# A change to a kernel

A Trainium2 kernel in raw Bass. Each change is traced through the code before it is run; then its result is given, and at the end why.

## The inputs

From the reference program:

~~~python
D_MODEL = 1024
BATCH = 1
SEQ = 1024
DEPTH = 1
DEC_BATCH = 8
DEC_SEQ = 8
PAST_LEN = 4096
PAGE_SIZE = 128
N_META = 16
BLOCK = 128
META_PAD = BLOCK - N_META
A_HEADS = 4
A_DK = 128
A_DV = 128
A_KW = A_HEADS * A_DK
A_VW = A_HEADS * A_DV
A_CONV = 4
A_CONV_CH = 2 * A_KW + A_VW
A_CHUNK = 64
B_HEADS = 8
B_KV_HEADS = 2
B_GROUP = B_HEADS // B_KV_HEADS
B_HD = 64
WINDOW = 128
C_CH = 512
C_CONV = 31
N_BRANCH = 3
BRANCH_W = 512
N_GROUPS = 4
EXP_PER_GROUP = 4
N_EXPERTS = N_GROUPS * EXP_PER_GROUP
TOP_K_IN_GROUP = 2
D_EXPERT = 256
EPS = 1e-6
SPLIT_SIZES = (A_KW, A_KW, A_VW, A_VW, A_HEADS, A_HEADS,
               B_HEADS * B_HD, B_KV_HEADS * B_HD, B_KV_HEADS * B_HD,
               2 * C_CH, N_BRANCH * D_MODEL)
IN_W = sum(SPLIT_SIZES)
kernel_name = 'hybrid_gdn_swa_conformer_hmoe_step'
~~~

## The kernel

This version passes the check below. Parts that the changes do not touch are left out, as marked.

~~~python
import numpy as np
# ... lines 2 to 7 stand in the diff
P = 128
D = 1024
KD = D // P
SEQ, NS, TS, NM = 1024, 8, 8, 16
S = NS * TS
TOK = S + SEQ
ALL = TOK + NM
NT = 1 + SEQ // P
H, DK = 4, 128
CONV, QKV = 4, 3 * H * DK
HB, KVH, HD = 8, 2, 64
W = 128
CC, CT = 512, 31
NG, EPG, E, F = 4, 4, 16, 256
# ... lines 22 to 28 left out
CH = 368
CHS = [(0, CH), (CH, CH), (2 * CH, CH)]
CHP = [(0, CH), (CH, CH), (2 * CH, TOK - 2 * CH)]
EXS, EXP_ = NS * (CONV - 1 + TS), CONV - 1 + NM + SEQ
# ... lines 33 to 35 left out
CI = 0
CU = CI + P
CN = CU + 2 * P
CS = CN + 2 * P
CSS = CS + 2 * P
CL = CSS + 2 * P
CQ = CL + 7 * P
C1 = CQ + NS + 1
# ... lines 44 to 50 stand in the diff
    c = np.zeros((P, NCST), np.float32)
    c[:, CI:CU] = np.eye(P)
    for n, seq in enumerate((seq0, np.zeros(P, int))):
        same = seq[:, None] == seq[None, :]
        upto = same & (i[:, None] <= i[None, :])
        c[:, CU + n * P:CU + (n + 1) * P] = upto
# ... lines 57 to 62 left out
    c[:, CQ:C1] = seq0[:, None] == np.arange(NS + 1)[None, :]
    c[:, C1:CB] = 1.0
    d = i[:, None] + P - np.arange(2 * P)[None, :]
    c[:, CB:CM] = np.where((d >= 0) & (d < W), 0, NEG)
    t = (i % TS)[:, None]
    j = np.arange(W + NM + TS)[None, :]
# ... lines 69 to 75 stand in the diff
        self.sem, self.names, self.next = sem, names.split(), 0
    def __call__(self, name):
        assert self.names[self.next % len(self.names)] == name, (name, self.names, self.next)
        self.next += 1
        return self.sem, 1
    def at(self, n, name):
        return self.sem, n * len(self.names) + (self.names.index(name) + 1)
def wait(e, value):
    sem, v = value
    if not isinstance(v, int) or v > 0:
# ... lines 86 to 103 stand in the diff
    def sem(name):
# ... lines 105 to 111 stand in the diff
    qw = small("qw", 1)
    eps = small("eps", 2)
    sink = small("sink", HB)
    sinkr = small("sinkr", 1)
    alog = small("alog", H)
    dtb = small("dtb", H)
# ... lines 118 to 125 left out
    R1 = up(cursor[0])
    R2 = R1 + KD * ALL
    R3 = R2 + 12 * ALL
    R4, R5, R6 = R3 + 4 * TOK, R3 + 8 * TOK, R3 + 12 * TOK
    RW = R3 + 16 * TOK
    hT = place("hT", R1, KD, ALL)
# ... lines 132 to 145 left out
    at = place("at", R3 + 4 * D, NAT)
# ... lines 147 to 192 left out
    gs = place("gs", RW + 6 * KD * P, 2, CH)
    gm = place("gm", RW + 6 * KD * P + 2 * CH, 2, CH)
    wo = place("wo", RW, KD, D)
    x2 = place("x2", R3, NT, D)
    wr = place("wr", RW + 8 * D, KD, NG + E)
    mst = place("mst", R2 + KD * TOK, KD, P)
# ... lines 199 to 205 stand in the diff
    esel = place("esel", RC + 144, NT, EPG)
    ra = place("ra", RC + 184, NT, E)
    rb = place("rb", RC + 328, NT, EPG)
    rc = place("rc", RC + 368, NT, EPG)
    rd = place("rd", RC + 408, NT, EPG)
# ... lines 211 to 220 stand in the diff
    w_in = A["w_in"][0]
    s_small, s_wat, s_out = sem("small_loaded"), sem("wat_loaded"), sem("outputs_written")
    s_hist, s_x, s_x0 = sem("hist_loaded"), sem("x_loaded"), sem("x0_loaded")
    s_w = [sem(f"w_slot{k}_loaded") for k in range(4)]
# ... lines 225 to 232 stand in the diff
    st = {}
    def steps(key, pe="", act="", dve="", pool=""):
        st[key] = tuple(Steps(sem(f"{key}_{n}"), s) if s else None
                        for n, s in (("pe", pe), ("act", act), ("dve", dve), ("pool", pool)))
    steps("pre", pe="hist", act="histT chistT", dve="vec")
    steps("A1", pe="tr proj", act="sq std", dve="rs h hTt", pool="hT")
# ... lines 239 to 244 left out
    steps("rows", pe="q u", act="q", dve="u")
    steps("l2", pe="ss", act="sq std", dve="norm")
    steps("at", pe="sc trm tra trb pv oT", act="exp PTa oT", dve="sc max den PTm PTb o", pool="q")
    steps("sa", pe="kT sc tr pv oT", act="kT exp PT", dve="qs sc max den o oT")
    steps("gd", pe="G kkpq kv At D1 " + " ".join(f"W{l} X{l}" for l in range(1, 7)) + " u v2 o dS",
          act="eG dec D1 " + " ".join(f"W{l}" for l in range(1, 7)) + " nw o",
          dve="cols arg At PT2 kq A D1 " + "B1 B2 X1 B3 X2 B4 X3 B5 X4 B6 X5 X6" + " vn S",
# ... lines 252 to 261 stand in the diff
        e.drain().then_inc(s_end, 1)
        e.wait_ge(s_end, 4 * k)
    def tile_cols(t):
        return bass.ds(S + P * (t - 1), P) if not isinstance(t, int) else slice(S + P * (t - 1), S + P * t)
    def ds(start, n):
        return slice(start, start + n) if isinstance(start, int) else bass.ds(start, n)
    def b3(ap, n):
        return ap.unsqueeze(2).to_broadcast([ap.shape[0], ap.shape[1], n])
    def b2(ap, n):
        return ap.unsqueeze(1).to_broadcast([ap.shape[0], n, ap.shape[1]])
    block = nc.Block()
    block.__enter__()
    @block.sync
    def _(sp):
        def load(dst, src, s):
            sp.dma_start(dst, src).then_inc(s, 16)
        def store(dst, src):
# ... lines 279 to 285 stand in the diff
        load(nrow[KD + 1:KD + 2, HD:P], A["swa_q_norm_w"], s_small)
        load(n2w[:], A["norm2_w"][0].rearrange("(p k) -> p k", k=KD), s_small)
        load(sink[:], A["swa_sinks"][0].partition_broadcast(P), s_small)
        load(alog[:], A["gdn_a_log"][0].partition_broadcast(P), s_small)
        load(dtb[:], A["gdn_dt_bias"][0].partition_broadcast(P), s_small)
        load(kw[:], A["swa_k_norm_w"][0].partition_broadcast(P), s_small)
# ... lines 292 to 294 left out
        sp.wait_ge(s_init, 1)
# ... lines 296 to 310 left out
        with sp.Fori(1, NT) as t:
            sp.wait_ge(*st["A1"][2].at(t - 1, "h"))
# ... lines 313 to 315 left out
        sp.wait_ge(*st["pre"][1].at(0, "chistT"))
        for k in range(4):
            load_w(ds(P * k, P), k)
        with sp.Fori(1, 3) as i:
            for k in range(4):
                sp.wait_ge(*st["bq"][0].at(i * 4 + k - 4, "proj"))
                load_w(ds(i * 4 * P + k * P, P), k)
        for k in range(4):
            sp.wait_ge(*st["bq"][0].at(8 + k, "proj"))
            load_w(ds(C_Z + P * k, P), k)
        for j in range(4):
            for g in range(2):
                k = 2 * (j % 2) + g
                sp.wait_ge(*(st["bz"][0].at(k, "proj") if j < 2 else
                             st["bu"][0].at(j - 2, ("gate", "value")[g])))
                load_w(ds(C_U + CC * (1 - g) + P * j, P), k)
        sp.wait_ge(*st["rows"][2].at(0, "u"))
        sp.wait_ge(*st["rows"][1].at(0, "q"))
# ... lines 334 to 338 left out
        sp.wait_ge(s_out, st_out["n"])
        sp.sem_inc(s_hq, 1)
        sp.wait_ge(s_end, 4)
# ... lines 342 to 346 left out
        sp.wait_ge(s_end, 8)
        load(vm[:], kv[S:S + NM, 0, P:2 * P], s_vm)
        sp.wait_ge(s_end, 12)
# ... lines 350 to 355 left out
        sp.wait_ge(s_end, 16)
        load(S0[:], A["state_gdn"][0].rearrange("b h k v -> k b h v"), s_S0)
        sp.wait_ge(*st["gd"][2].at(0, "S"))
        store(O["state_gdn_s"][0].rearrange("b h k v -> k b h v"), S0[:])
        sp.wait_ge(*st["gd"][2].at(NT - 1, "S"))
        store(O["state_gdn_p"][0, 0].rearrange("h k v -> k h v"), St[:])
        sp.wait_ge(s_out, st_out["n"])
        sp.sem_inc(s_sT, 1)
# ... lines 364 to 368 left out
                load(bw[:, k, r], A["w_branch"][0, r][:, ds(P * n, P)].rearrange("(k p) n -> p k n", p=P), s_gw[k])
        sp.wait_ge(s_end, 24)
        load_m(0, 0)
        load_m(1, 1)
        with sp.Fori(1, 4) as i:
# ... lines 374 to 402 stand in the diff
        def mm(out, lhsT, rhs, start=True, stop=True):
            return pe.matmul(out, lhsT, rhs, start=start, stop=stop, skip_group_check=True)
        def tr(out, in_):
            n = in_.shape[0]
            return pe.transpose(out, in_, cst[0:n, CI:CI + n])
        pe.wait_ge(s_small, 16 * N_SMALL)
# ... lines 409 to 416 left out
        tr(ps[:, 4, 0:KD + 2], nrow[:]).then_inc(*st["pre"][0]("hist"))
        PA1, AA1, DA1, LA1 = st["A1"]
        PA2, AA2, DA2, _ = st["A2"]
        def a1(t):
# ... lines 421 to 426 left out
            m.then_inc(*PA1("tr"))
# ... lines 428 to 437 left out
        def a2(t):
# ... lines 439 to 443 left out
            tr(ps[:, 5, 0:P], at[:, 520:648]).then_inc(*PA2("qkT"))
# ... lines 445 to 458 left out
        def bq(n, k):
            pe.wait_ge(s_w[k], 16 * (n // 4) + 16 if isinstance(n, int) else n * 4 + 16 - 4 * k)
# ... lines 461 to 467 left out
        PZ, AZ, _, _ = st["bz"]
        for k in range(4):
            pe.wait_ge(s_w[k], 64)
            proj(k, k % 2, CHP, AB.at(10 + k, "ev") if k < 2 else AZ.at(k - 2, "z")).then_inc(*PZ("proj"))
# ... lines 472 to 478 left out
        PL, AL, DL, _ = st["ln"]
        pe.wait_ge(*DU.at(3, "conv"))
        for c, (c0, n) in enumerate(CHP):
            if c:
                pe.wait_ge(*AL.at(c - 1, "std"))
# ... lines 484 to 486 left out
            pe.wait_ge(*AL.at(c, "sq"))
# ... lines 488 to 490 left out
        PR, AR, DR, _ = st["rows"]
# ... lines 492 to 498 left out
        pe.wait_ge(*AL.at(2, "std"))
# ... lines 500 to 502 left out
        P2, A2, D2, _ = st["l2"]
        def l2(n):
            pe.wait_ge(*A2.at(n, "sq"))
# ... lines 506 to 515 left out
        def attend(t, n):
            first = isinstance(n, int)
# ... lines 518 to 563 left out
        PS, AS, DS, _ = st["sa"]
# ... lines 565 to 570 left out
        for b in range(NS):
            for g in range(KVH):
                r = slice(HD * g, HD * (g + 1))
                m0 = 32 * (2 * (b % 2) + g)
                c0 = (W + NM + TS) * (b // 2 % 3)
# ... lines 576 to 603 left out
        def delta(t):
            first = isinstance(t, int)
# ... lines 606 to 623 left out
            for l in range(1, 7):
# ... lines 625 to 631 left out
                heads(lambda h: mm(bank(7, h), G["Dm"][:, h], G["Wt"][:, h])).then_inc(*PG(f"X{l}"))
# ... lines 633 to 680 left out
        PN, AN, DN, _ = st["gn"]
        with pe.Fori(0, H) as h:
            pe.wait_ge(*AN.at(h, "sq"))
# ... lines 684 to 686 left out
            pe.wait_ge(*AN.at(h, "std"))
        end_phase(pe, 6)
        PM, AM, DM, _ = st["mg"]
# ... lines 690 to 711 left out
        PO, AO, DO, LO = st["op"]
        pe.wait_ge(s_wo, 48)
        def outproj(t):
            first = isinstance(t, int)
            rows = S if first else P
            pe.wait_ge(*LO.at(t, "stage"))
# ... lines 718 to 720 left out
            m.then_inc(*PO("mix"))
            pe.wait_ge(*DO.at(t, "h"))
            for k in range(KD):
                m = tr(ps[:, 2 + k // 4, P * (k % 4):P * (k % 4) + rows], he[0:rows, k:D:KD])
            m.then_inc(*PO("tr"))
            pe.wait_ge(*DO.at(t, "hT"))
            for k in range(KD):
                m = mm(ps[0:rows, 4, 0:NG + E], h2t[:, k, 0:rows], wr[:, k], k == 0, k == KD - 1)
            m.then_inc(*PO("rt"))
# ... lines 730 to 770 stand in the diff
            return act.activation(out, in_, fn, **kw)
        e1, e128 = eps[:, 0:1], eps[:, 1:2]
        act.wait_ge(*st["pre"][0].at(0, "hist"))
        f(histT[:].rearrange("p c n -> p (c n)"), ps[:, 0, 0:12 * NHR], ACT.Copy).then_inc(*st["pre"][1]("histT"))
        f(chistT[:, 0:2].rearrange("p c n -> p (c n)"), ps[:, 1, 0:480], ACT.Copy)
        f(chistT[:, 2:4].rearrange("p c n -> p (c n)"), ps[:, 2, 0:480], ACT.Copy).then_inc(*st["pre"][1]("chistT"))
        PA1, AA1, DA1, _ = st["A1"]
        PA2, AA2, DA2, _ = st["A2"]
        act.wait_ge(s_init, 2)
        def a1(t):
            if isinstance(t, int):
                act.wait_ge(s_x0, 32)
            else:
                act.wait_ge(s_x, t * 16)
                act.wait_ge(*DA1.at(t - 1, "rs"))
            f(sqj[:], xt[:], ACT.Square, accum_out=st1[:, 0:1]).then_inc(*AA1("sq"))
            act.drain()
            f(st1[:, 1:2], st1[:, 0:1], ACT.Sqrt, scale=1.0 / D, bias=e1).then_inc(*AA1("std"))
        def a2(t):
# ... lines 790 to 794 left out
            f(at[:, NAT // 2:NAT], ps[:, 3, 0:NAT // 2], ACT.Copy).then_inc(*AA2("at"))
            act.drain()
            f(sq2[:], at[:, 8:8 + NQK], ACT.Square).then_inc(*AA2("sq2"))
# ... lines 798 to 801 left out
            f(kT[:, ds(P * t, P)], ps[:, 5, 0:P], ACT.Copy).then_inc(*AA2("qT"))
# ... lines 803 to 807 left out
        _, AGB, DGB, _ = st["gb"]
# ... lines 809 to 818 left out
        def bq(n, k):
# ... lines 820 to 830 left out
            f(exP(p)[:, CONV - 1:o], ps[:, q + 2, CH - NM:CH], ACT.Copy).then_inc(*AB("ev"))
        def silu(n):
            act.wait_ge(*DB.at(n, "conv"))
            f(qkv[:, ds(n, 1), :], qkv[:, ds(n, 1), :], ACT.Silu).then_inc(*AB("silu"))
# ... lines 835 to 841 left out
        PZ, AZ, _, _ = st["bz"]
# ... lines 843 to 855 left out
        PL, AL, DL, _ = st["ln"]
        for c, (c0, n) in enumerate(CHP):
            act.wait_ge(*DL.at(c, "cent"))
            f(sqb[:, :, 0:n], oc[:, :, c0:c0 + n], ACT.Square).then_inc(*AL("sq"))
            act.wait_ge(*PL.at(c, "var"))
            f(rsb[:, 0, 0:n], ps[:, 7, 0:n], ACT.Sqrt, scale=1.0 / CC, bias=e1).then_inc(*AL("std"))
# ... lines 862 to 866 left out
        PR, AR, DR, _ = st["rows"]
        act.wait_ge(*PR.at(0, "q"))
        f(hq[:, 0, :], ps[0:24, 0:3, :].rearrange("p b n -> p (b n)"), ACT.Copy)
        f(hq[0:3, 1, :], ps[0:3, 3:6, :].rearrange("p b n -> p (b n)"), ACT.Copy).then_inc(*AR("q"))
        P2, A2, D2, _ = st["l2"]
# ... lines 872 to 889 left out
        def attend(t, n):
# ... lines 891 to 895 left out
            f(PT[:, 0:4].rearrange("p h n -> p (h n)"), ps[:, 0:2, :].rearrange("p b n -> p (b n)"),
              ACT.Copy).then_inc(*AT_("PTa"))
# ... lines 898 to 906 left out
        PS, AS, DS, _ = st["sa"]
# ... lines 908 to 910 left out
        f(kTw[:, :, W + NM:], kT[:, 0:S].rearrange("p (b n) -> p b n", b=NS), ACT.Copy).then_inc(*AS("kT"))
# ... lines 912 to 915 left out
        act.wait_ge(*PS.at(0, "tr"))
        f(PTw[:].rearrange("p q n -> p (q n)"), ps[:, 0, :], ACT.Copy)
        f(PTn[:].rearrange("p q n -> p (q n)"), ps[0:NM + TS, 1, :], ACT.Copy).then_inc(*AS("PT"))
# ... lines 919 to 922 left out
        def delta(t):
            first = isinstance(t, int)
# ... lines 925 to 928 left out
            act.wait_ge(*DG.at(t, "cols"))
# ... lines 930 to 934 left out
            f(flat(G["Dt"][:]), ps[:, 6, :], ACT.Copy).then_inc(*AG("D1"))
            for l in range(1, 7):
                act.wait_ge(*PG.at(t, f"W{l}"))
                f(flat(G["Wt"][:]), ps[:, 5, :], ACT.Copy).then_inc(*AG(f"W{l}"))
            act.wait_ge(*PG.at(t, "u"))
            f(flat(G["nwT"][:]), ps[:, 4, :], ACT.Copy, scale=-1.0).then_inc(*AG("nw"))
# ... lines 941 to 947 left out
            cols = slice(0, n) if first else bass.ds(S + NM + P * (t - 1), P)
# ... lines 949 to 954 left out
        PN, AN, DN, _ = st["gn"]
        def gnorm(h):
            f(gnt[:], qkv[:, ds(h, 1), :].rearrange("p a n -> p (a n)"), ACT.Square).then_inc(*AN("sq"))
# ... lines 958 to 962 left out
            m.then_inc(*AN("std"))
# ... lines 964 to 967 left out
        PM, AM, DM, _ = st["mg"]
# ... lines 969 to 979 left out
        merge(0)
        with act.Fori(1, KD) as n:
            merge(n)
        end_phase(act, 7)
        PO, AO, DO, _ = st["op"]
# ... lines 985 to 991 stand in the diff
        outproj(0)
        with act.Fori(1, NT) as t:
            outproj(t)
        _, AR_, DR_, _ = st["rt"]
        act.wait_ge(*DR_.at(0, "gm"))
        f(ra[:, :, 0:NG], ra[:, :, 0:NG], ACT.Exp).then_inc(*AR_("eg"))
# ... lines 998 to 1017 stand in the diff
            return ve.tensor_tensor(out, a, b, op)
        def ts(out, a, s1, op0, s2=None, op1=ALU.bypass):
            return ve.tensor_scalar(out, a, s1, s2, op0, op1)
        def stt(out, a, s, b, op0, op1):
            return ve.scalar_tensor_tensor(out=out, in0=a, scalar=s, in1=b, op0=op0, op1=op1)
# ... lines 1023 to 1035 left out
        PA2, AA2, DA2, _ = st["A2"]
        def a1(t):
            ve.wait_ge(*AA1.at(t, "std"))
            ve.reciprocal(st1[:, 2:3], st1[:, 1:2]).then_inc(*DA1("rs"))
            ve.drain()
            ts(ht[:], xt[:], st1[:, 2:3], ALU.mult).then_inc(*DA1("h"))
            ve.wait_ge(*PA1.at(t, "tr"))
            if not isinstance(t, int):
                ve.wait_ge(*PA1.at(t - 1, "proj"))
                ve.wait_ge(*LA1.at(t - 1, "hT"))
# ... lines 1046 to 1049 left out
        def a2(t):
# ... lines 1051 to 1058 left out
            rs = st2[:, 20:28].rearrange("p (g j) -> p g j", g=2).unsqueeze(3).to_broadcast([P, 2, 4, HD])
# ... lines 1060 to 1064 left out
            tt(kk, kk, b2(kw[:], KVH), ALU.mult).then_inc(*DA2("qk"))
# ... lines 1066 to 1073 left out
        _, AGB, DGB, _ = st["gb"]
# ... lines 1075 to 1080 left out
        ts(tmp36[:], tmp36[:], 0.0, ALU.max).then_inc(*DGB("m"))
# ... lines 1082 to 1086 left out
        stt(ab[:, :, 0:H], tmp36[:], -1.0, b2(alog[:], NT), ALU.mult, ALU.mult).then_inc(*DGB("g"))
        end_phase(ve, 1)
        PB, AB, DB, LB = st["bq"]
        def bq(n, k):
# ... lines 1091 to 1093 left out
            es = ext[:, p, 0:EXS].rearrange("p (b n) -> p b n", b=NS)
# ... lines 1095 to 1143 left out
        PL, AL, DL, _ = st["ln"]
        for c, (c0, n) in enumerate(CHP):
# ... lines 1146 to 1155 left out
        PR, AR, DR, _ = st["rows"]
        ve.wait_ge(*PR.at(0, "u"))
        ve.tensor_copy(hu[:], ps[0:S + CT - 1, 6, :]).then_inc(*DR("u"))
        P2, A2, D2, _ = st["l2"]
# ... lines 1160 to 1206 left out
        PS, AS, DS, _ = st["sa"]
# ... lines 1208 to 1211 left out
        for r in range(4):
            rows, g, n = slice(32 * r, 32 * r + 32), r % 2, W + NM + TS
# ... lines 1214 to 1248 left out
        def delta(t):
            first = isinstance(t, int)
# ... lines 1251 to 1253 left out
            ve.tensor_copy(gsm[:, 0:8], ps[:, 7, 0:8]).then_inc(*DG("cols"))
# ... lines 1255 to 1264 left out
            tt(G["AtT"][:], G["AtT"][:], b2(cc(CS + v * P), H), ALU.mult).then_inc(*DG("At"))
# ... lines 1266 to 1274 left out
            tt(G["Am"][:], hb(5), b3(beta, P), ALU.mult).then_inc(*DG("A"))
# ... lines 1276 to 1278 left out
            tt(G["Dm"][:], b2(ident, H), G["B0"][:], ALU.subtract).then_inc(*DG("D1"))
            tt(G["B1"][:], G["Am"][:], b2(cc(CL + P), H), ALU.mult).then_inc(*DG("B1"))
            for l in range(1, 7):
# ... lines 1282 to 1286 left out
                ve.wait_ge(*PG.at(t, f"X{l}"))
                if l < 6:
                    tt(flat(G["Dm"][:]), flat(G["Dm"][:]), ps[:, 6, :], ALU.subtract)
                tt(flat(G["Dt"][:]), flat(G["Dt"][:]), ps[:, 7, :], ALU.subtract).then_inc(*DG(f"X{l}"))
# ... lines 1291 to 1321 left out
        PN, AN, DN, _ = st["gn"]
        ve.wait_ge(s_sT, 1)
        with ve.Fori(0, H) as h:
            ve.wait_ge(*AN.at(h, "std"))
# ... lines 1326 to 1332 left out
            stt(o[:, S:], raw[:, S + NM:], nvec[:, KD:KD + 1], gstd[:, S:], ALU.mult, ALU.mult).then_inc(*DN("b"))
        end_phase(ve, 6)
        PM, AM, DM, _ = st["mg"]
        with ve.Fori(0, KD) as n:
            for c, (c0, w) in enumerate(CHP):
                q = 3 * n + c
                o = mT[:, ds(n, 1), c0:c0 + w].rearrange("p a n -> p (a n)")
                for r in range(3):
# ... lines 1341 to 1346 left out
                    tt(gm[:, r % 2, 0:w], ps[:, 2 * r + 1, 0:w], gs[:, r % 2, 0:w], ALU.mult).then_inc(*DM(f"m{r}"))
# ... lines 1348 to 1351 left out
        PO, AO, DO, LO = st["op"]
# ... lines 1353 to 1356 left out
        def outproj(t):
            first = isinstance(t, int)
            rows = S if first else P
            x = x2[0:rows, ds(t, 1), :].rearrange("p a n -> p (a n)")
            ve.wait_ge(*PO.at(t, "mix"))
            ve.wait_ge(s_xe, 16 * t + 16)
            tt(x, ps[0:rows, 0:2, :].rearrange("p b n -> p (b n)"), xe[0:rows, :], ALU.add).then_inc(*DO("x2"))
# ... lines 1364 to 1373 stand in the diff
            m.then_inc(*DO("hT"))
# ... lines 1375 to 1380 stand in the diff
        _, AR_, DR_, _ = st["rt"]
        def d(ins):
            ve.drain()
            return ins
        def first_max(hot, x, m, i):
# ... lines 1386 to 1390 left out
            ve.drain()
            ve.tensor_reduce(i, hot, AX.X, ALU.min)
            ve.drain()
            tt(hot, b2(iota4[:], NT), b3(i, EPG), ALU.is_equal)
            ve.drain()
# ... lines 1396 to 1401 stand in the diff
        tt(c4, rl[:, :, NG:].rearrange("p t (g k) -> p t g k", g=NG), g4, ALU.mult)
        ve.drain()
        ve.tensor_reduce(esel[:], comb[:].rearrange("p t (g k) -> p t k g", g=NG), AX.X, ALU.add)
        ve.drain()
        first_max(rb[:], esel[:], r1[:, 2], r1[:, 3])
        stt(rc[:], rb[:], NEG, esel[:], ALU.mult, ALU.add)
# ... lines 1408 to 1442 stand in the diff
        for p in range(2):
            po.memset(ext[:, p, EXS:EXS + CONV - 1], 0.0)
        po.memset(uxt[:, UXS:UXS + CT - 1], 0.0)
        PA1, AA1, DA1, LA1 = st["A1"]
        def a1(t):
            po.wait_ge(*DA1.at(t, "hTt"))
            if isinstance(t, int):
                cp(hT[:, :, 0:S], hTt[:, :, 0:S])
                cp(hT[:, :, TOK:ALL], hTt[:, :, S:S + NM]).then_inc(*LA1("hT"))
            else:
                cp(hT[:, :, tile_cols(t)], hTt[:]).then_inc(*LA1("hT"))
# ... lines 1454 to 1458 left out
        def bq(n, k):
            es = ext[:, k % 2, 0:EXS].rearrange("p (b n) -> p b n", b=NS)
            if not (isinstance(n, int) and n < 2):
                po.wait_ge(*DB.at(n - 2, "conv"))
            cp(es[:, :, 0:CONV - 1],
               histT[:, ds(n, 1), 0:NS * (CONV - 1)].rearrange("p a (b n) -> p (a b) n", b=NS)).then_inc(*LB("hist"))
            po.wait_ge(*AB.at(n, "ev"))
# ... lines 1466 to 1475 left out
        for j in range(4):
            if j:
                po.wait_ge(*DU.at(j - 1, "conv"))
            cp(us[:, :, 0:CT - 1], chistT[:, j].rearrange("p (b n) -> p b n", b=NS)).then_inc(*LU("hist"))
            po.wait_ge(*DU.at(j, "u"))
            cp(utail[:, j, 0:S].rearrange("p (b n) -> p b n", b=NS), us[:, :, CT - 1:])
            cp(utail[:, j, S:], uxt[:, UXS + UXP - (CT - 1):]).then_inc(*LU("tail"))
# ... lines 1483 to 1485 left out
        cp(qst[:], qT[:, :, P:2 * P]).then_inc(*LT_("q"))
        with po.Fori(2, NT) as t:
            po.wait_ge(*PT_.at(t - 2, "sc"))
            cp(kst[:], kT[:, ds(P * (t - 1), 2 * P)])
            cp(qst[:], qT[:, :, ds(P * t, P)]).then_inc(*LT_("q"))
# ... lines 1491 to 1494 left out
        po.drain()
        cp(gsm[:, 16:24], ab[:, 0, :])
        cp(stg[:, :, 0:S + NM], qkv[:, :, 0:S + NM]).then_inc(*LG("stage"))
        with po.Fori(1, NT) as t:
            po.wait_ge(*DG.at(t - 1, "A"))
            po.wait_ge(*PG.at(t - 1, "kv"))
            cp(gsm[:, 16:24], ab[:, ds(t, 1), :].rearrange("p a n -> p (a n)"))
            cp(stg[:], qkv[:, :, bass.ds(S + NM + P * (t - 1), P)]).then_inc(*LG("stage"))
# ... lines 1503 to 1505 left out
        PO, AO, DO, LO = st["op"]
        def outproj(t):
            first = isinstance(t, int)
            rows = S if first else P
            cols = slice(0, S) if first else tile_cols(t)
# ... lines 1511 to 1523 stand in the diff
        "y_prompt": (1, SEQ, D), "y_sample": (NS, TS, D), "state_gdn_p": (1, 1, H, DK, DK),
        "cache_gdn_conv_p": (1, 1, CONV - 1, QKV), "cache_swa_kv_p": (1, 1, W, 2, KVH, HD),
        "cache_meta_kv_p": (1, 1, NM, 2, KVH, HD), "cache_conv_p": (1, 1, CT - 1, CC),
        "state_gdn_s": (1, NS, H, DK, DK), "cache_gdn_conv_s": (1, NS, CONV - 1, QKV),
        "cache_swa_kv_s": (1, NS, W, 2, KVH, HD), "cache_conv_s": (1, NS, CT - 1, CC)}
    return outs
def kernel(**inputs):
# ... lines 1531 to 1535 left out
    A = {k[3:]: nc.dram_tensor(k, v.shape, F32, kind="ExternalInput").ap() for k, v in arrays.items()}
    O = {k: nc.dram_tensor(f"out_{k}", s, F32, kind="ExternalOutput").ap() for k, s in launch_io().items()}
# ... lines 1538 to 1540 left out
~~~

## The check

Each version is built for the chip and then run in the instruction-level simulator with its race detector on. The run must end, and the outputs must be finite and agree with the reference within bounds. A version can fail by a data race, a semaphore race, a deadlock, NaN or inf, wrong values, a read of memory that it has not written, or a refusal by the build. The simulator fills memory that was never written with NaN and refuses most reads of bytes that still belong to an earlier tile.

## Change 1, to the kernel above

~~~diff
--- before.py
+++ after.py
@@ -2,6 +2,8 @@
 import concourse.bass as bass
 from concourse import mybir
 F32 = mybir.dt.float32
+U32 = mybir.dt.uint32
+I32 = mybir.dt.int32
 ALU = mybir.AluOpType
 ACT = mybir.ActivationFunctionType
 AX = mybir.AxisListType
@@ -44,7 +46,14 @@
 CB = C1 + P
 CM = CB + 2 * P
 CR = CM + W + NM + TS
-NCST = CR + HB
+CV = CR + HB
+NSLOT = (2 * TOK - 16) // P + 16
+assert NSLOT % 2 == 0
+CW = CV + NT
+CX = CW + NSLOT
+CY = CX + NT
+NCST = CY + E * E
+NC0 = CV
 def constants():
     i = np.arange(P)
     seq0 = np.where(i < S, i // TS, np.where(i < S + NM, NS, -1 - i))
@@ -69,7 +78,11 @@
     ok = np.where(j < W, j > t, np.where(j < W + NM, True, j - W - NM <= t))
     c[:, CM:CR] = np.where(ok, 0, NEG)
     head = (i // 32 % 2) * 4 + i % 32 // TS
-    c[:, CR:] = head[:, None] == np.arange(HB)[None, :]
+    c[:, CV:CW] = P * np.arange(NT)
+    c[:, CW:CX] = np.arange(NSLOT)
+    c[:, CX:CY] = np.where(np.arange(NT) == 0, i[:, None], S - P + P * np.arange(NT) + i[:, None])
+    c[:, CY:] = (np.arange(E)[None, :] < np.arange(E)[:, None]).reshape(1, -1)
+    c[:, CR:CV] = head[:, None] == np.arange(HB)[None, :]
     return c
 class Steps:
     def __init__(self, sem, names):
@@ -86,18 +99,18 @@
         e.wait_ge(sem, v)
 def build(nc, A, O):
     names = {}
-    def place(name, at, *shape, parts=P):
+    def place(name, at, *shape, parts=P, dt=F32):
         n = int(np.prod(shape))
         assert at + n <= WORDS, (name, at + n, WORDS)
         names[name] = (at, n)
-        return nc.alloc_sbuf_tensor_at(name, [parts, *shape], F32, offset=BASE + 4 * at)
+        return nc.alloc_sbuf_tensor_at(name, [parts, *shape], dt, offset=BASE + 4 * at)
     def up(n):
         return (n + 7) // 8 * 8
     def small(name, *shape):
         at = cursor[0]
         cursor[0] = up(at + int(np.prod(shape)))
         return place(name, at, *shape)
-    cursor = [up(NCST)]
+    cursor = [up(NC0)]
     BASE = (nc.sbuf_base + 63) // 64 * 64
     WORDS = (nc.sbuf_usable_end - BASE) // 4
     sems = {}
@@ -105,7 +118,7 @@
         sems[name] = nc.alloc_semaphore(name)
         return sems[name]
     ps = nc.alloc_psum_tensor("psum", [P, 8, 512], F32)
-    cst = place("cst", 0, NCST)
+    cst = place("cst", 0, NC0)
     nvec = small("nvec", KD + 2)
     n2w = small("n2w", KD)
     dvec = small("dvec", 4, CT + 3)
@@ -199,7 +212,6 @@
     xe = place("xe", R2 + KD * TOK + D, D)
     he = place("he", R2 + KD * TOK + 2 * D, D)
     h2t = place("h2t", R2 + KD * TOK + 3 * D, KD, P)
-    h2 = place("h2", R1, KD, TOK)
     rl = place("rl", RW + 8 * D + 160, NT, NG + E)
     RC = RW + 8 * D + 160 + 184
     comb = place("comb", RC, NT, E)
@@ -211,10 +223,36 @@
     goh = place("goh", RC + 448, NT, NG)
     r1 = place("r1", RC + 488, 8, NT)
     iota4 = place("iota4", RC + 560, EPG)
+    ohs = place("ohs", R1, 2, NT, E)
+    ohm = place("ohm", R1 + 288, NT, E)
+    cnt = place("cnt", R1 + 432, NT + 1, E)
+    slot = place("slot", R1 + 592, NT, E)
+    big = place("big", R1 + 736, NSLOT * E)
+    til = place("til", R1 + 1264, 4, E)
+    slf = place("slf", R1 + 1328, 2, NT)
+    texf = place("texf", R1 + 1352, NSLOT)
+    wts = place("wts", R1 + 1392, 2, NT)
+    sqe = place("sqe", R1 + 1416, D)
+    slu = place("slu", R1 + 2440, 2, NT, dt=U32)
+    tok = place("tok", R1 + 2464, NT, dt=U32)
+    tex = place("tex", R1 + 2480, NSLOT, dt=I32)
+    idx = place("idx", R1 + 2520, NSLOT, dt=U32)
+    zid = place("zid", R1 + 2560, NSLOT, dt=U32)
+    rcs = place("rcs", R1 + 2624 + 4 * D, NCST - NC0)
+    slb = place("slb", R1 + 2944 + 4 * D, 2, NT)
+    slm = place("slm", R1 + 2968 + 4 * D, 2, NT)
+    idc = [place(f"idc{k}", R1 + 2600 + 8 * k, 1, dt=U32) for k in range(2)]
     ew = [place("ew0", R2, 3, 2048), place("ew1", R3 + NT * D, 3, 2048)]
-    hid = place("hid", R2 + 6144, 2, TOK)
-    sg = place("sg", R2 + 6144 + 2 * TOK, 2, CH)
-    assert R2 + 6144 + 2 * TOK + 2 * CH <= R3 and R3 + NT * D + 6144 <= RW
+    xg = place("xg", R2 + 6144, 2, D)
+    xT = place("xT", R2 + 6144 + 2 * D, KD, P)
+    sg = place("sg", R2 + 6144 + 3 * D, 2, P)
+    hid = place("hid", R2 + 6144 + 3 * D + 256, 2, 2, P)
+    yt = place("yt", R2 + 6144 + 3 * D + 768, 2, D)
+    yg = place("yg", R1 + 2624, 2, 2, D)
+    assert R2 + 6144 + 5 * D + 768 <= R3 and R3 + NT * D + 6144 <= RW and NCST - NC0 <= 320 and R1 + 3000 + 4 * D <= R2
+    h2_rows = nc.dram_tensor("h2_rows", [TOK, D], F32).ap()
+    y_slots = nc.dram_tensor("y_slots", [NSLOT * P, D], F32).ap()
+    slot_tok = nc.dram_tensor("slot_tok", [NSLOT * P, 1], U32).ap()
     def cc(a, n=P):
         return cst[:, a:a + n]
     ident = cc(CI)
@@ -225,8 +263,13 @@
     s_end = sem("phase_ended")
     s_vm, s_win, s_S0 = sem("vm_loaded"), sem("win_loaded"), sem("state_loaded")
     s_gw = [sem(f"merge_w{k}_loaded") for k in range(2)]
-    s_wo, s_xe = sem("wo_loaded"), sem("xe_loaded")
+    s_wo, s_xe, s_rc = sem("wo_loaded"), sem("xe_loaded"), sem("routing_constants_loaded")
     s_ew = [sem(f"expert_w{k}_loaded") for k in range(2)]
+    s_h2, s_zt, s_sc, s_idx = (sem(n) for n in ("h2_rows_stored", "table_cleared", "table_scattered", "table_loaded"))
+    s_xg = [sem(f"rows{k}_gathered") for k in range(2)]
+    s_ys, s_rt = [sem(f"y{k}_stored") for k in range(2)], sem("routing_read")
+    s_yg = [sem(f"y{k}_gathered") for k in range(2)]
+    s_cast = sem("tables_cast")
     s_vnT, s_vnP, s_vx, s_dS0, s_vx2 = (sem(n) for n in ("samples_wS_out", "samples_v_new", "v_spread", "samples_dS", "samples_S_done"))
     N_SMALL, N_HIST, N_WIN = 12, 7, 3 + NS
     s_init, s_hq, s_sT = sem("init_done"), sem("cache_rows_done"), sem("state_out_done")
@@ -252,10 +295,11 @@
           pool="stage")
     steps("gn", pe="ss", act="sq std", dve="a b")
     steps("mg", pe="g0 b0 g1 b1 g2 b2", act="s0 s1 s2", dve="m0 m1 m2")
-    steps("op", pe="mix tr rt", act="sq std", dve="x2 rs h hT rl", pool="stage h2")
-    steps("rt", act="eg es", dve="gm em w")
-    steps("ch", pe="c", act="s", dve="h")
-    steps("dn", pe="y", dve="acc")
+    steps("op", pe="mix tr rt", act="sq std", dve="x2 rs h hT rl", pool="stage")
+    steps("rt", pe="cnt", act="eg es", dve="gm em oh w tab")
+    steps("gu", pe="tr gu", act="s", dve="xT h")
+    steps("dn", pe="y", act="y0", dve="y1")
+    steps("fin", dve="y")
     phase = {"n": 0}
     marks = {}
     def end_phase(e, k):
@@ -279,7 +323,7 @@
             st_out["n"] += 16
             sp.dma_start(dst, src).then_inc(s_out, 16)
         st_out = {"n": 0}
-        load(cst[:], A["consts"], s_small)
+        load(cst[:], A["consts"][:, 0:NC0], s_small)
         load(nrow[0:KD, :], A["norm1_w"][0].rearrange("(k p) -> k p", p=P), s_small)
         load(nrow[KD:KD + 1, :], A["gdn_norm_w"], s_small)
         load(nrow[KD + 1:KD + 2, 0:HD], A["swa_q_norm_w"], s_small)
@@ -374,29 +418,54 @@
             for k in range(2):
                 sp.wait_ge(*st["mg"][0].at(3 * (2 * i + k) - 4, "b2"))
                 load_m(2 * i + k, k)
-        def load_e(e, k):
-            for m, name in enumerate(("moe_w_gate", "moe_w_up")):
-                load(ew[k][:, m, :], A[name][0][ds(e, 1)].rearrange("e (p k) f -> p (e k f)", k=KD), s_ew[k])
-            load(ew[k][:, 2, :].rearrange("p (k n) -> p k n", k=2),
-                 A["moe_w_down"][0][ds(e, 1)].rearrange("e (k p) n -> p (e k) n", p=P), s_ew[k])
         sp.wait_ge(s_end, 28)
+        load(rcs[:], A["consts"][:, NC0:NCST], s_rc)
         load(wo[:], A["w_out"][0].rearrange("(k p) n -> p k n", p=P), s_wo)
         load(wr[:, :, 0:NG], A["router_group_w"][0].rearrange("(p k) n -> p k n", k=KD), s_wo)
         load(wr[:, :, NG:NG + E], A["router_expert_w"][0].rearrange("(p k) n -> p k n", k=KD), s_wo)
+        load(xe[0:S, :], A["x_sample"].rearrange("b t d -> (b t) d"), s_xe)
+        sp.wait_ge(s_cast, 1)
+        load(slot_tok.rearrange("(p i) a -> p (i a)", p=P), zid[:], s_zt)
+        sp.wait_ge(*st["op"][2].at(0, "x2"))
+        load(xe[:], A["x_prompt"][0][0:P, :], s_xe)
+        sp.wait_ge(*st["op"][2].at(0, "h"))
+        load(h2_rows[0:S, :], he[0:S, :], s_h2)
+        with sp.Fori(1, NT - 1) as t:
+            sp.wait_ge(*st["op"][2].at(t, "x2"))
+            load(xe[:], A["x_prompt"][0][ds(P * t, P), :], s_xe)
+            sp.wait_ge(*st["op"][2].at(t, "h"))
+            load(h2_rows[ds(S + P * (t - 1), P), :], he[:], s_h2)
+        sp.wait_ge(*st["op"][2].at(NT - 1, "h"))
+        load(h2_rows[TOK - P:TOK, :], he[:], s_h2)
+        def load_e(i, k):
+            e = sp.value_load(tex[0:1, ds(i, 1)], min_val=0, max_val=E - 1)
+            for m, name in enumerate(("moe_w_gate", "moe_w_up")):
+                load(ew[k][:, m, :], A[name][0][bass.ds(e, 1)].rearrange("e (p k) f -> p (e k f)", k=KD), s_ew[k])
+            load(ew[k][:, 2, :].rearrange("p (k n) -> p k n", k=2),
+                 A["moe_w_down"][0][bass.ds(e, 1)].rearrange("e (k p) n -> p (e k) n", p=P), s_ew[k])
+        def store_y(i, k):
+            sp.wait_ge(*st["dn"][1].at(i, "y0"))
+            sp.wait_ge(*st["dn"][2].at(i, "y1"))
+            load(y_slots.rearrange("(p i) d -> p i d", p=P)[:, ds(i, 1), :], yt[:, k:k + 1], s_ys[k])
+        sp.wait_ge(s_end, 32)
+        sp.wait_ge(s_sc, 32 * NT)
+        load(idx[:], slot_tok.rearrange("(p i) a -> p (i a)", p=P), s_idx)
+        load_e(0, 0)
         load_e(1, 1)
-        load(xe[0:S, :], A["x_sample"].rearrange("b t d -> (b t) d"), s_xe)
-        with sp.Fori(1, NT) as t:
-            sp.wait_ge(*st["op"][2].at(t - 1, "x2"))
-            load(xe[:], A["x_prompt"][0][ds(P * (t - 1), P), :], s_xe)
-        sp.wait_ge(s_end, 32)
-        load_e(0, 0)
-        with sp.Fori(1, E // 2) as i:
+        with sp.Fori(0, (NSLOT - 2) // 2) as j:
             for k in range(2):
-                sp.wait_ge(*st["dn"][0].at((2 * i + k - 1) * 2 * NT - 1, "y"))
-                load_e(2 * i + k, k)
-        sp.wait_ge(s_end, 36)
-        store(O["y_sample"].rearrange("b t d -> (b t) d"), x2[0:S, 0, :])
-        store(O["y_prompt"][0].rearrange("(t p) d -> p t d", p=P), x2[:, 1:NT, :])
+                i = 2 * j + k
+                sp.wait_ge(*st["dn"][0].at(i, "y"))
+                load_e(i + 2, k)
+                store_y(i, k)
+        for k in range(2):
+            store_y(NSLOT - 2 + k, k)
+        for t in range(NT):
+            sp.wait_ge(*st["fin"][2].at(t, "y"))
+            if t == 0:
+                store(O["y_sample"].rearrange("b t d -> (b t) d"), x2[0:S, 0, :])
+            else:
+                store(O["y_prompt"][0, P * (t - 1):P * t, :], x2[:, t, :])
         sp.wait_ge(s_out, st_out["n"])
     @block.tensor
     def _(pe):
@@ -730,41 +799,49 @@
         outproj(0)
         with pe.Fori(1, NT) as t:
             outproj(t)
+        pe.wait_ge(*st["rt"][2].at(0, "oh"))
+        mm(ps[:, 5, 0:NT * E], cc(CU + P), ohm[:].rearrange("p t e -> p (t e)"))
+        mm(ps[:, 6, 0:NT * E], cc(C1), ohm[:].rearrange("p t e -> p (t e)")).then_inc(*st["rt"][0]("cnt"))
         end_phase(pe, 8)
-        PXC, _, DXC, _ = st["ch"]
-        PY, _, DY, _ = st["dn"]
-        def expert(e, k, w):
-            first = isinstance(e, int) and e == 0
+        PGU, AGU, DGU, _ = st["gu"]
+        PY, AY, DY, _ = st["dn"]
+        def turn(i, k, w):
+            pe.wait_ge(s_xg[k], w)
+            for a in range(KD):
+                m = tr(ps[:, a // 4, P * (a % 4):P * (a % 4 + 1)], xg[:, k, a:D:KD])
+            m.then_inc(*PGU("tr"))
+        def gate_up(i, k, w):
             pe.wait_ge(s_ew[k], w)
-            for ft in range(2):
-                for c, (c0, n) in enumerate(CHP):
-                    q = (e * 2 + ft) * 3 + c
-                    b = (3 * ft + c) % 2
-                    if not (first and ft == 0 and c < 2):
-                        pe.wait_ge(*DXC.at(q - 2, "h"))
-                    for m_ in range(2):
-                        for a in range(KD):
-                            m = mm(ps[:, 2 * b + m_, 0:n],
-                                   ew[k][:, m_, F * a + P * ft:F * a + P * (ft + 1)], h2[:, a, c0:c0 + n],
-                                   a == 0, a == KD - 1)
-                    m.then_inc(*PXC("c"))
-            pe.wait_ge(*DXC.at(e * 6 + 5, "h"))
-            for t in range(NT):
-                rows = S if t == 0 else P
-                for f in range(2):
-                    q = (e * NT + t) * 2 + f
-                    if not (first and t < 2):
-                        pe.wait_ge(*DY.at(q - (2 if t == 0 else 4), "acc"))
-                    for a in range(2):
-                        m = mm(ps[0:rows, 4 + 2 * (t % 2) + f, :], hid[:, a, 0:S] if t == 0 else hid[:, a, tile_cols(t)],
-                               ew[k][:, 2, D * a + 512 * f:D * a + 512 * (f + 1)], a == 0, a == 1)
-                    m.then_inc(*PY("y"))
-        for k in range(2):
-            expert(k, k, 48)
-        with pe.Fori(1, E // 2) as i:
-            for k in range(2):
-                expert(2 * i + k, k, 48 * i + 48)
-        end_phase(pe, 9)
+            pe.wait_ge(*DGU.at(i, "xT"))
+            for m_ in range(2):
+                for ft in range(2):
+                    for a in range(KD):
+                        m = mm(ps[:, 2 + k, 2 * P * m_ + P * ft:2 * P * m_ + P * (ft + 1)],
+                               ew[k][:, m_, F * a + P * ft:F * a + P * (ft + 1)], xT[:, a], a == 0, a == KD - 1)
+            m.then_inc(*PGU("gu"))
+        def down(i, k):
+            pe.wait_ge(*DGU.at(i, "h"))
+            if not (isinstance(i, int) and i < 2):
+                pe.wait_ge(*AY.at(i - 2, "y0"))
+                pe.wait_ge(*DY.at(i - 2, "y1"))
+            for f in range(2):
+                for a in range(2):
+                    m = mm(ps[:, 4 + 2 * k + f, :], hid[:, k, a], ew[k][:, 2, D * a + 512 * f:D * a + 512 * (f + 1)],
+                           a == 0, a == 1)
+            m.then_inc(*PY("y"))
+        turn(0, 0, 16)
+        gate_up(0, 0, 48)
+        turn(1, 1, 16)
+        with pe.Fori(0, (NSLOT - 2) // 2) as j:
+            for k in (1, 0):
+                i = 2 * j + 2 - k
+                u = j if k else j + 1
+                gate_up(i, k, 48 * u + 48)
+                turn(i + 1, 1 - k, 16 * (j + 1) + 16)
+                down(i - 1, 1 - k)
+        gate_up(NSLOT - 1, 1, 24 * NSLOT)
+        down(NSLOT - 2, 0)
+        down(NSLOT - 1, 1)
     @block.scalar
     def _(act):
         def f(out, in_, fn, **kw):
@@ -985,7 +1062,7 @@
         def outproj(t):
             rows = S if isinstance(t, int) else P
             act.wait_ge(*DO.at(t, "x2"))
-            f(he[0:rows, :], x2[0:rows, ds(t, 1), :].rearrange("p a n -> p (a n)"), ACT.Square,
+            f(sqe[0:rows, :], x2[0:rows, ds(t, 1), :].rearrange("p a n -> p (a n)"), ACT.Square,
               accum_out=st1[0:rows, 0:1]).then_inc(*AO("sq"))
             act.drain()
             f(st1[0:rows, 1:2], st1[0:rows, 0:1], ACT.Sqrt, scale=1.0 / D, bias=eps[0:rows, 0:1]).then_inc(*AO("std"))
@@ -998,20 +1075,29 @@
         act.wait_ge(*DR_.at(0, "em"))
         f(r1[:, 4], r1[:, 4], ACT.Exp).then_inc(*AR_("es"))
         end_phase(act, 8)
-        PXC, AXC, DXC, _ = st["ch"]
-        def expert(e):
-            for ft in range(2):
-                for c, (c0, n) in enumerate(CHP):
-                    q = (e * 2 + ft) * 3 + c
-                    b = (3 * ft + c) % 2
-                    act.wait_ge(*PXC.at(q, "c"))
-                    if not (isinstance(e, int) and e == 0 and ft == 0 and c < 2):
-                        act.wait_ge(*DXC.at(q - 2, "h"))
-                    f(sg[:, b, 0:n], ps[:, 2 * b, 0:n], ACT.Silu).then_inc(*AXC("s"))
-        expert(0)
-        with act.Fori(1, E) as e:
-            expert(e)
-        end_phase(act, 9)
+        PGU, AGU, DGU, _ = st["gu"]
+        PY, AY, DY, _ = st["dn"]
+        def silu_gate(i, k):
+            act.wait_ge(*PGU.at(i, "gu"))
+            if not (isinstance(i, int) and i == 0):
+                act.wait_ge(*DGU.at(i - 1, "h"))
+            f(sg[:].rearrange("p f n -> p (f n)"), ps[:, 2 + k, 0:2 * P], ACT.Silu).then_inc(*AGU("s"))
+        def y0(i, k, w):
+            act.wait_ge(*PY.at(i, "y"))
+            if w is not None:
+                act.wait_ge(s_ys[k], w)
+            f(yt[:, k, 0:512], ps[:, 4 + 2 * k, :], ACT.Copy).then_inc(*AY("y0"))
+        silu_gate(0, 0)
+        for i in (1, 2):
+            silu_gate(i, i % 2)
+            y0(i - 1, (i - 1) % 2, None)
+        with act.Fori(1, (NSLOT - 2) // 2) as j:
+            for k in (1, 0):
+                silu_gate(2 * j + 2 - k, k)
+                y0(2 * j + 1 - k, 1 - k, 16 * j)
+        silu_gate(NSLOT - 1, 1)
+        for k in range(2):
+            y0(NSLOT - 2 + k, k, 8 * NSLOT - 16)
     @block.vector
     def _(ve):
         def tt(out, a, b, op):
@@ -1364,10 +1450,10 @@
             ve.wait_ge(*AO.at(t, "std"))
             ve.reciprocal(st1[0:rows, 2:3], st1[0:rows, 1:2]).then_inc(*DO("rs"))
             ve.drain()
+            if not first:
+                ve.wait_ge(s_h2, 16 * t)
             ts(he[0:rows, :], x, st1[0:rows, 2:3], ALU.mult).then_inc(*DO("h"))
             ve.wait_ge(*PO.at(t, "tr"))
-            if not first:
-                ve.wait_ge(*LO.at(t - 1, "h2"))
             for f in range(2):
                 m = tt(h2t[:, 4 * f:4 * f + 4, 0:rows], ps[:, 2 + f, :].rearrange("p (k n) -> p k n", k=4)[:, :, 0:rows],
                        b3(n2w[:, 4 * f:4 * f + 4], rows), ALU.mult)
@@ -1375,6 +1461,9 @@
             ve.wait_ge(*PO.at(t, "rt"))
             tt(rl[0:rows, ds(t, 1), :].rearrange("p a n -> p (a n)"), ps[0:rows, 4, 0:NG + E], rbias[0:rows, :], ALU.add)\
                 .then_inc(*DO("rl"))
+        ve.memset(zid[:], 0)
+        ve.wait_ge(s_rc, 16)
+        ve.tensor_copy(tok[:], rcs[:, CX - NC0:CY - NC0]).then_inc(s_cast, 1)
         outproj(0)
         with ve.Fori(1, NT) as t:
             outproj(t)
@@ -1396,6 +1485,7 @@
         ve.drain()
         gl = rl[:, :, 0:NG]
         first_max(goh[:], gl, r1[:, 0], r1[:, 1])
+        ve.memset(goh[S:P, 0, :], 0.0)
         tt(ra[:, :, 0:NG], gl, b3(r1[:, 0], NG), ALU.subtract).then_inc(*DR_("gm"))
         g4 = goh[:].unsqueeze(3).to_broadcast([P, NT, NG, EPG])
         c4 = comb[:].rearrange("p t (g k) -> p t g k", g=NG)
@@ -1408,35 +1498,108 @@
         ve.drain()
         first_max(rd[:], rc[:], r1[:, 4], r1[:, 5])
         tt(r1[:, 4], r1[:, 4], r1[:, 2], ALU.subtract).then_inc(*DR_("em"))
+        for k, hot in enumerate((rb, rd)):
+            tt(ohs[:, k].rearrange("p t (g k) -> p t g k", g=NG), g4,
+               hot[:].unsqueeze(2).to_broadcast([P, NT, NG, EPG]), ALU.mult)
+        ve.drain()
+        tt(ohm[:], ohs[:, 0], ohs[:, 1], ALU.add).then_inc(*DR_("oh"))
         ve.wait_ge(*AR_.at(0, "es"))
         ve.tensor_reduce(r1[:, 6], ra[:, :, 0:NG], AX.X, ALU.add)
-        tt(rc[:], rd[:], b3(r1[:, 4], EPG), ALU.mult)
         ve.drain()
         stt(r1[:, 7], r1[:, 4], 1.0, r1[:, 6], ALU.add, ALU.mult)
-        tt(rc[:], rc[:], rb[:], ALU.add)
         ve.drain()
         ve.reciprocal(r1[:, 7], r1[:, 7])
         ve.drain()
-        tt(rc[:], rc[:], b3(r1[:, 7], EPG), ALU.mult)
-        ve.drain()
-        tt(c4, g4, rc[:].unsqueeze(2).to_broadcast([P, NT, NG, EPG]), ALU.mult).then_inc(*DR_("w"))
+        ts(wts[:, 0], r1[:, 7], 1.0, ALU.mult)
+        tt(wts[:, 1], r1[:, 7], r1[:, 4], ALU.mult).then_inc(*DR_("w"))
+        ve.wait_ge(*st["rt"][0].at(0, "cnt"))
+        ve.memset(cnt[:, 0, :], 0.0)
+        tot = ps[:, 6, 0:NT * E].rearrange("p (t e) -> p t e", e=E)
+        for t in range(NT):
+            ve.drain()
+            tt(cnt[:, t + 1, :], cnt[:, t, :], tot[:, t, :], ALU.add)
+        ve.drain()
+        tt(slot[:], ps[:, 5, 0:NT * E].rearrange("p (t e) -> p t e", e=E), cnt[:, 0:NT, :], ALU.add)
+        b16 = big[:, 0:E * NT].rearrange("p (e m) -> p e m", m=NT)
+        tt(b16, b3(cnt[:, NT, :], NT), b2(rcs[:, 0:CW - NC0], E), ALU.is_gt)
+        ve.drain()
+        ve.tensor_reduce(til[:, 0], b16, AX.X, ALU.add)
+        ve.drain()
+        bee = big[:, 0:E * E].rearrange("p (e f) -> p e f", f=E)
+        tt(bee, b2(til[:, 0], E), rcs[:, CY - NC0:].rearrange("p (e f) -> p e f", f=E), ALU.mult)
+        ve.drain()
+        ve.tensor_reduce(til[:, 1], bee, AX.X, ALU.add)
+        ve.drain()
+        tt(til[:, 2], til[:, 0], til[:, 1], ALU.add)
+        bie = big[:].rearrange("p (i e) -> p i e", e=E)
+        tt(bie, b2(til[:, 2], NSLOT), b3(rcs[:, CW - NC0:CX - NC0], E), ALU.is_le)
+        ve.drain()
+        ve.tensor_reduce(texf[:], bie, AX.X, ALU.add)
+        ve.drain()
+        ts(texf[:], texf[:], float(E - 1), ALU.min)
+        for k in range(2):
+            for to, x in ((slf, slot[:]), (slb, b2(til[:, 1], NT))):
+                tt(ohm[:], ohs[:, k], x, ALU.mult)
+                ve.drain()
+                ve.tensor_reduce(to[:, k], ohm[:], AX.X, ALU.add)
+                ve.drain()
+        rank, first, m_ = (x[:].rearrange("p k t -> p (k t)") for x in (slf, slb, slm))
+        brm = big[:, 0:2 * NT * NT].rearrange("p (a m) -> p a m", m=NT)
+        tt(brm, b3(rank, NT), b2(rcs[:, 0:CW - NC0], 2 * NT), ALU.is_gt)
+        ve.drain()
+        ve.tensor_reduce(m_, brm, AX.X, ALU.add)
+        stt(rank, rank, float(NSLOT), first, ALU.mult, ALU.add)
+        ve.drain()
+        stt(rank, m_, float(1 - NSLOT * P), rank, ALU.mult, ALU.add)
+        ve.drain()
+        ts(rank, rank, float(NSLOT * P - 1 - NSLOT), ALU.add)
+        ve.drain()
+        ve.tensor_copy(slu[:], slf[:])
+        ve.tensor_copy(tex[:], texf[:]).then_inc(*DR_("tab"))
         end_phase(ve, 8)
-        PXC, AXC, DXC, _ = st["ch"]
-        PY, _, DY, _ = st["dn"]
-        with ve.Fori(0, E) as e:
-            for ft in range(2):
-                for c, (c0, n) in enumerate(CHP):
-                    b = (3 * ft + c) % 2
-                    ve.wait_ge(*AXC.at((e * 2 + ft) * 3 + c, "s"))
-                    tt(hid[:, ft, c0:c0 + n], ps[:, 2 * b + 1, 0:n], sg[:, b, 0:n], ALU.mult).then_inc(*DXC("h"))
-            for t in range(NT):
-                rows = S if t == 0 else P
-                for f in range(2):
-                    ve.wait_ge(*PY.at((e * NT + t) * 2 + f, "y"))
-                    x = x2[0:rows, t, 512 * f:512 * (f + 1)]
-                    stt(x, ps[0:rows, 4 + 2 * (t % 2) + f, :], comb[0:rows, t, ds(e, 1)], x, ALU.mult, ALU.add)\
-                        .then_inc(*DY("acc"))
-        end_phase(ve, 9)
+        PGU, AGU, DGU, _ = st["gu"]
+        PY, AY, DY, _ = st["dn"]
+        def columns(i):
+            ve.wait_ge(*PGU.at(i, "tr"))
+            for f in range(2):
+                m = tt(xT[:, 4 * f:4 * f + 4], ps[:, f, :].rearrange("p (k n) -> p k n", k=4),
+                       b3(n2w[:, 4 * f:4 * f + 4], P), ALU.mult)
+            m.then_inc(*DGU("xT"))
+        def hidden(i, k):
+            ve.wait_ge(*AGU.at(i, "s"))
+            if not (isinstance(i, int) and i < 2):
+                ve.wait_ge(*PY.at(i - 2, "y"))
+            tt(hid[:, k], ps[:, 2 + k, 2 * P:4 * P].rearrange("p (f n) -> p f n", f=2), sg[:], ALU.mult)\
+                .then_inc(*DGU("h"))
+        def y1(i, k, w):
+            ve.wait_ge(*PY.at(i, "y"))
+            if w is not None:
+                ve.wait_ge(s_ys[k], w)
+            ve.tensor_copy(yt[:, k, 512:D], ps[:, 5 + 2 * k, :]).then_inc(*DY("y1"))
+        columns(0)
+        hidden(0, 0)
+        for i in (1, 2):
+            columns(i)
+            hidden(i, i % 2)
+            y1(i - 1, (i - 1) % 2, None)
+        with ve.Fori(1, (NSLOT - 2) // 2) as j:
+            for k in (1, 0):
+                columns(2 * j + 2 - k)
+                hidden(2 * j + 2 - k, k)
+                y1(2 * j + 1 - k, 1 - k, 16 * j)
+        columns(NSLOT - 1)
+        hidden(NSLOT - 1, 1)
+        for k in range(2):
+            y1(NSLOT - 2 + k, k, 8 * NSLOT - 16)
+        for t in range(NT):
+            rows = S if t == 0 else P
+            ve.wait_ge(s_yg[t % 2], 32 * (t // 2) + 32)
+            x = x2[0:rows, t, :]
+            for k in range(2):
+                m = stt(x, yg[0:rows, t % 2, k], wts[0:rows, k, t:t + 1], x, ALU.mult, ALU.add)
+                if k == 0:
+                    ve.drain()
+            m.then_inc(*st["fin"][2]("y"))
     @block.gpsimd
     def _(po):
         cp = po.tensor_copy
@@ -1511,13 +1674,41 @@
             if not first:
                 po.wait_ge(*PO.at(t - 1, "mix"))
             cp(mst[:, :, 0:rows], mT[:, :, cols]).then_inc(*LO("stage"))
-            po.wait_ge(*DO.at(t, "hT"))
-            cp(h2[:, :, cols], h2t[:, :, 0:rows]).then_inc(*LO("h2"))
         outproj(0)
         with po.Fori(1, NT) as t:
             outproj(t)
+        po.wait_ge(*st["rt"][2].at(0, "tab"))
+        po.wait_ge(s_zt, 16)
+        for t in range(NT):
+            rows = S if t == 0 else P
+            for k in range(2):
+                po.indirect_dma_start(out=slot_tok, out_offset=bass.IndirectOffsetOnAxis(ap=slu[0:rows, k, t:t + 1], axis=0),
+                                      in_=tok[0:rows, t:t + 1], in_offset=None).then_inc(s_sc, 16)
         end_phase(po, 8)
-        end_phase(po, 9)
+        PGU, AGU, DGU, _ = st["gu"]
+        def gather(i, k):
+            cp(idc[k][:], idx[:, ds(i, 1)]).then_inc(s_rt, 1)
+            po.wait_ge(s_rt, i + 1)
+            po.indirect_dma_start(out=xg[:, k], out_offset=None, in_=h2_rows,
+                                  in_offset=bass.IndirectOffsetOnAxis(ap=idc[k][:], axis=0)).then_inc(s_xg[k], 16)
+        po.wait_ge(s_idx, 16)
+        po.wait_ge(s_h2, 16 * NT)
+        gather(0, 0)
+        gather(1, 1)
+        with po.Fori(0, (NSLOT - 2) // 2) as j:
+            for k in range(2):
+                po.wait_ge(*PGU.at(2 * j + k, "tr"))
+                gather(2 * j + k + 2, k)
+        for k in range(2):
+            po.wait_ge(s_ys[k], 8 * NSLOT)
+        for t in range(NT):
+            rows = S if t == 0 else P
+            if t >= 2:
+                po.wait_ge(*st["fin"][2].at(t - 2, "y"))
+            for k in range(2):
+                po.indirect_dma_start(out=yg[0:rows, t % 2, k], out_offset=None, in_=y_slots,
+                                      in_offset=bass.IndirectOffsetOnAxis(ap=slu[0:rows, k, t:t + 1], axis=0))\
+                    .then_inc(s_yg[t % 2], 16)
     block.__exit__(None, None, None)
 def launch_io():
     outs = {
~~~

### Trace

1. Hunks in order.
- Dtypes U32 and I32; constants CV, CW, CX, CY and NC0; NSLOT; new table columns.
- `place` gains `dt`; `cst` is placed with NC0.
- `h2` is dropped. `ohs`, `ohm`, `cnt`, `slot`, `big`, `til` and others sit in R1; `xg`, `xT`, `hid`, `yt` in R2; three DRAM tensors are added.
- New semaphores s_rc, s_h2, s_zt, s_sc, s_idx, s_xg, s_ys, s_rt, s_yg, s_cast. Step lists op, rt, gu, dn, fin.
- SP: row stores, table clear, expert loads by register, y stores, final stores.
- PE: counts in banks 5 and 6; `turn`, `gate_up`, `down` on banks 0 to 7.
- ACT: `sqe`, `silu_gate`, `y0`.
- DVE: `he` wait, `zid` and `tok`, routing tables, `columns`, `hidden`, `y1`, final sum.
- Pool: scatters, row gathers, y gathers.

2. Sizes. S=64, TOK=1088, NT=9. NSLOT = 2160//128 + 16 = 32, even. With 2176 assignments over 16 experts, the largest sum of ceilings is 32, so the slots suffice. R1 holds 8*1104 = 8832 words and the new names end by 3000+4096 = 7096. R2 use ends at 6144+5120+768 = 12032, below 12*1104 = 13248. The constants tail is 9+32+9+256 = 306, below 320. Space closes.

3. Is the slot formula right? `cc(CU + P)` is the inclusive triangle over all rows, so a rank r runs from 1. `m_` counts multiples of 128 (0 included) below r, which is ceil(r/128). The wanted slot is (r-1-128(m-1))*32 + first + m-1, equal to 32r + first + m(1-4096) + 4096-32-1. The code has `float(1 - NSLOT * P)` and `float(NSLOT * P - 1 - NSLOT)`. These match, and all values stay far below 2^24. The "(p i)" DRAM view puts row p of tile i at 32p+i, the same convention. Closed.

4. Row stores. `he` is now written only by DVE, after `ve.wait_ge(s_h2, 16 * t)`; ACT's square goes to `sqe`. SP stores tile 0, then 1 to 7 in the loop, then tile 8 at 960 = 64+128*7. That makes nine increments of 16, and Pool waits for `16 * NT`. The `xe` loads bring prompt block t for tile t+1 after x2 of tile t. Closed.

5. Table clear and scatter. `zid` is set before `tok`, whose copy raises s_cast; SP waits for it. Pool waits s_zt 16 before 18 scatters, and SP waits 32*9 = 288 = 18*16 before loading `idx`. Destinations are distinct by step 3 for valid rows; tile 0 scatters only 64 rows. The tile 0 tail is kept out of the counts by the `goh` memset. Whether rl's unused rows are finite depends on lines left out.

6. DVE routing, walked instruction by instruction for same-engine dependencies. The Trainium skill's VectorE page states that a read after a write on the same engine is not safe from program order: without a semaphore a following op can read stale data. The kernel answers with `ve.drain()` between dependent ops, as in `first_max`.
- `first_max(goh...)` ends in a drain. Then comes `ve.memset(goh[S:P, 0, :], 0.0)`, then `tt(ra...)`, then `tt(c4, rl..., g4, ALU.mult)`, where g4 is a view of `goh`. No drain or wait stands between the memset and the read. One unrelated op lies between; by the page's measurement that op removes staleness on the chip, yet nothing explicit orders the pair. Open.
- `cnt`: memset, then a drain at the head of each trip, and a drain after the loop. Ordered.
- `tt(b16...)` reads `cnt` after that drain; then drain, reduce to `til[:, 0]`, drain, `bee`, drain, reduce to `til[:, 1]`, drain. Ordered.
- `tt(til[:, 2], til[:, 0], til[:, 1], ALU.add)` is followed by the Python name `bie = ...`, which emits nothing, and then `tt(bie, b2(til[:, 2], NSLOT), ...)`. The second op reads the 16 words that the first writes. No drain, no wait, no intervening instruction. Is there a semaphore? Neither op has `then_inc`. This is an unordered read after write on every schedule.
- The rest: `texf`, `slf`, `slb`, `m_` and `rank` each have a drain before their dependent reader.

7. PE loop. Bounds: j from 0 to 14. At j=0: gate_up(1,1,48), turn(2,0,32), down(0,0); gate_up(2,0,96), turn(3,1,32), down(1,1). At j=14 the last turn is 31 with 256 = 16 gathers. The tail gate_up(31) waits 768 = 48*16. Banks 2+k are reused only after down(i-2) waited for h(i-2). Banks 0 and 1 are reused after the xT wait. Matmuls complete in order per the Trainium skill's TensorE page, so tr(i) also frees xT. Closed.
One point stays: `down` with a loop value waits `AY.at(i - 2, "y0")`, which at j=0 is -1 for down(0) and 0 for down(1). A signed comparison passes at once. Treatment of a negative register value is settled by no printed line.

8. ACT and DVE trips: the peeled i=1,2 give y0(0), y0(1) without waits. In the loop y0(2j) and y0(2j+1) wait 16*j, exactly the j earlier stores of that parity. The tail waits 240 = 15*16. `sg` is guarded by h(i-1), and `hid[:, k]` by y(i-2). Closed.

9. SP loads experts i+2 after y(i), all three reads of ew[k] being done by then; `tex` is complete before s_end 32. Stores are 16 per parity, 256 = 8*NSLOT, which Pool awaits before gathering y. `yt` overlaps the old `he`; its writes follow gathers that follow s_h2. Closed.

10. Pool: `idc` is copied, raises s_rt, and is waited for before the gather. `xg[k]` is refilled after tr(i). The final gathers use 32 per tile and reuse after fin(t-2); the two `stt` on x have a drain between them. Closed.

11. Weighing. Counts, slots and space hold. The certain defect is `til[:, 2]` written and read by adjacent VectorE ops with nothing between; the `goh` memset read through `g4` comes slightly earlier in the same stream and is also unfenced. Both are SBUF races on one engine, met before any expert work. The negative wait is a lesser risk. The forecast is that the race detector reports a data race in the routing block.

Verdict before the run: it fails with a data race (chance of passing: 14 in 100).

### Result

The version failed with a data race.

~~~text
RaceCondition: Single-core race (core 0)
READ(goh_156) without proper synchronization with prior op WRITE(goh_156) which is DVE instruction #1254, but this READ is only synchronized with DVE instructions through #1253.
Prior Instruction I-5287 : DVE Memset out=[dt.float32@goh_156_set+2304:[[36, 64], [1, 4]]] mode=Const constant=0 
Current Instruction I-5289 : DVE TensorTensor out=[dt.float32@comb_150_set:[[144, 128], [1, 144]]] in=[dt.float32@rl_149_set+4:[[180, 128], [20, 9], [1, 16]], dt.float32@goh_156_set:[[36, 128], [1, 36], [0, 4]]] op=AluOpType.mult 
~~~

## Why change 1 failed

Another version passed the same check. Against the failing version (the hunks that bear on the fault; 5 others are left out):

~~~diff
--- before.py
+++ after.py
@@ -1486,6 +1496,7 @@
         gl = rl[:, :, 0:NG]
         first_max(goh[:], gl, r1[:, 0], r1[:, 1])
         ve.memset(goh[S:P, 0, :], 0.0)
+        ve.drain()
         tt(ra[:, :, 0:NG], gl, b3(r1[:, 0], NG), ALU.subtract).then_inc(*DR_("gm"))
         g4 = goh[:].unsqueeze(3).to_broadcast([P, NT, NG, EPG])
         c4 = comb[:].rearrange("p t (g k) -> p t g k", g=NG)
@@ -1531,6 +1542,7 @@
         ve.tensor_reduce(til[:, 1], bee, AX.X, ALU.add)
         ve.drain()
         tt(til[:, 2], til[:, 0], til[:, 1], ALU.add)
+        ve.drain()
         bie = big[:].rearrange("p (i e) -> p i e", e=E)
         tt(bie, b2(til[:, 2], NSLOT), b3(rcs[:, CW - NC0:CX - NC0], E), ALU.is_le)
         ve.drain()
~~~

The checker objects to a same-engine read after write on VectorE. `ve.memset(goh[S:P, 0, :], 0.0)` writes `goh` on 64 partitions from element 2304 = 64 × 36, the start of partition 64 (I-5287, DVE #1254). The next VectorE op, `tt(ra[:, :, 0:NG], ...)`, is unrelated. Then `tt(c4, ..., g4, ALU.mult)` (I-5289) reads all of `goh` through `g4`. No drain or wait stands between them, so the reader is covered only "through #1253". The rule comes from the message: an intervening op does not count as synchronization.

The repair's `ve.drain()` after the memset orders the pair. The second added drain, after `tt(til[:, 2], ...)`, fences a later pair that this run never reached.

For the reported pair the Trainium skill's VectorE page points to the checker only. One intervening DVE op removed the staleness in its measured cases. By its model, an op whose output starts in another quadrant than the last SBUF output is held until all earlier ones finish, and here the memset starts at partition 64 and `ra` at 0. Message and page thus differ, and the drain mainly satisfies the check. The `til` pair has neither protection: its ops are adjacent and both start at partition 0, so stale reads on a chip are possible (not run).

The trace in hindsight. The forecast was right. Step 6 decided it: it quoted the memset, the unrelated op and the reader through `g4`, but left the pair "Open". Step 11 put `til[:, 2]` first as "the certain defect" while placing `goh` "slightly earlier in the same stream"; the message names `goh`. The passing version drains both. The result settles that one intervening op does not satisfy the detector. It leaves step 7's doubt about a wait for -1 unsettled, since the failing run stopped earlier and the printed hunks of the passing version do not show that wait. Step 5 left rl's unused rows to lines left out.

To carry over. When a small VectorE write is added to a chain fenced by drains, find the next op that reads those bytes through any view and check for a drain or semaphore between them; an unrelated op in between does not satisfy this race detector.
